# A change to a kernel

A Trainium2 kernel in raw Bass. Each change is traced through the code before it is run; then its result is given, and at the end why.

## The inputs

From the reference program:

~~~python
D_MODEL = 1024
BATCH = 1
SEQ = 1024
DEPTH = 1
CHUNK = 64
Q_BLOCK = 128
NORM_EPS = 1e-6
GDN_HEADS = 4
GDN_HEAD_DIM = 128
GDN_WIDTH = GDN_HEADS * GDN_HEAD_DIM
CONV_WIDTH = 4
MLA_HEADS = 8
MLA_NOPE_DIM = 64
MLA_ROPE_DIM = 32
MLA_V_DIM = 64
MLA_Q_RANK = 256
MLA_KV_RANK = 128
MLA_WIDTH = MLA_HEADS * MLA_V_DIM
ROPE_THETA = 10000.0
MIX_WIDTH = GDN_WIDTH + MLA_WIDTH
D_FF = 4 * D_MODEL
IN_SIZES = (GDN_WIDTH, GDN_WIDTH, GDN_WIDTH, GDN_WIDTH, GDN_HEADS, GDN_HEADS,
            MLA_Q_RANK, MLA_KV_RANK, MLA_ROPE_DIM)
IN_WIDTH = 4 * GDN_WIDTH + 2 * GDN_HEADS + MLA_Q_RANK + MLA_KV_RANK + MLA_ROPE_DIM
CONV_WIDTH_2 = 512
CONV_GROUPS = 8
CONV_TAPS = 3
N_HEADS = 8
HEAD_DIM = 64
ATTN_WIDTH = N_HEADS * HEAD_DIM
D_FF_2 = 4 * D_MODEL
N_MOD = 6
EPS = 1e-6
IN_COLS = 3 * CONV_WIDTH_2 + 3 * ATTN_WIDTH + 2 * D_MODEL
_drawn_inputs = setup_inputs
def setup_inputs(seed=0):
    out = dict(first_inputs(seed))
    for name, value in second_inputs(seed + 1).items():
        if name != "x":
            out[name + "_2"] = value
    return out
def setup_inputs(seed=0):
    import zlib
    import numpy as np
    out = dict(_drawn_inputs(seed))
    spreads = {}
    factors = {'q_norm': 3.555,
     'b_ada_2': 5.437,
     'g_post_mix_2': 4.236,
     'g_pre_mlp_2': 4.196,
     'g_post_mlp_2': 4.137}
    for name, (base, spread) in spreads.items():
        noise = np.random.default_rng([zlib.crc32(name.encode()), seed]).standard_normal(out[name].shape)
        drawn = base * np.exp(spread * noise) if base else spread * noise
        out[name] = __import__('jax').numpy.asarray(drawn.astype(out[name].dtype))
    for name, factor in factors.items():
        out[name] = (out[name] * factor).astype(out[name].dtype)
    return out
~~~

## The kernel

This version passes the check below. Parts that the changes do not touch are left out, as marked.

~~~python
import math
from contextlib import ExitStack
import concourse.bass as bass
import numpy as np
from concourse import mybir
F32 = mybir.dt.float32
F32R = mybir.dt.float32r
I32 = mybir.dt.int32
ALU = mybir.AluOpType
ACT = mybir.ActivationFunctionType
AX_X = mybir.AxisListType.X
P = 128
D = 1024
SEQ = 1024
NT = SEQ // P
KD = D // P
HALF = 512
EPS = 1e-6
D_FF = 4 * D
GDN_HEADS = 4
# ... lines 21 to 37 left out
GDN_PANELS = 3 * GDN_HEADS
# ... lines 39 to 96 left out
def gdn_blocks():
    return [(h, c, g) for h in range(2) for c in range(2) for g in range(2)]
def gdn_half(g):
    return slice(g * CHUNK, (g + 1) * CHUNK)
MLA_PAIRS = MLA_HEADS // 2
MLA_CHUNKS = 6
MLA_STEPS = (0, 1, 3, 4, 5, 7)
MLA_BANKS = (1, 3, 1, 3, 7, 7)
MLA_FIRST_BANKS = (7, 0, 1, 2, 3, 6)
MLA_FIRST_FEATS = (2, 4, 4, 4, 5, 6)
LAT_GROUPS = ((0, 0), (1, 0), (0, 1), (1, 1), (2, 0), (2, 1), (3, 0), (3, 1))
LAT_BANKS = (7, 0, 1, 2, 3, 6, 4, 5)
V_BANKS = (4, 5, 7, 0, 1, 2, 3, 6)
def mla_chunk_count(i, n):
    return MLA_CHUNKS * i + n + 1 if i < 2 else (MLA_CHUNKS + 2) * i - 3 + n + 1 + (1 if n >= 2 else 0)
def mla_sum_count(i, half):
    if half == 0:
        return (MLA_CHUNKS + 2) * i + 13 if i < MLA_PAIRS - 1 else (MLA_CHUNKS + 2) * MLA_PAIRS - 1
    return mla_chunk_count(i + 2, 1) + 1 if i < MLA_PAIRS - 2 else (MLA_CHUNKS + 2) * MLA_PAIRS - (2 if i == MLA_PAIRS - 2 else 0)
def lagged(i, before, s, lag, items):
    if s >= lag:
        return i, s - lag
    return None if before is None else (before, items + s - lag)
TWO_PI = 2 * math.pi
TWO_PI_MID = math.floor((TWO_PI - 6.28125) * 2 ** 21) / 2 ** 21
TWO_PI_PARTS = (6.28125, TWO_PI_MID, TWO_PI - 6.28125 - TWO_PI_MID)
ROUND = 1.5 * 2.0 ** 23
PI_BELOW = 3.1415925
C_ID, C_ONES, C_CSUM, C_STRICT, C_CHUNK = 0, 128, 256, 384, 512
LEVELS = (1, 2, 4, 8, 16, 32)
C_LEVEL = 640
C_ID64 = C_LEVEL + CHUNK * len(LEVELS)
C_CSUM64 = C_ID64 + CHUNK
C_KEYCAP = C_CSUM64 + CHUNK
C_FREQ = C_KEYCAP + P
C_SIGN = C_FREQ + 1
C_QUARTER = C_SIGN + 1
C_QUARTER_ANGLE = C_QUARTER + 1
N_CONST = C_QUARTER_ANGLE + 1
V_MIXPRE, V_FFNPRE, V_QN, V_KVN, V_CONV = 0, 8, 16, 18, 19
V_GPREMIX2 = V_CONV + CONV_W * GDN_PANELS
V_GPREMLP2 = V_GPREMIX2 + KD
V_CONV2 = V_GPREMLP2 + KD
N_VEC = V_CONV2 + CONV2_TAPS * (CONV2 // P)
N_BADA = N_MOD * KD
N_VEC2 = N_BADA + KD
def constants():
    c = np.zeros((P, N_CONST), np.float32)
    r, k = np.arange(P)[:, None], np.arange(P)[None, :]
    same = r // CHUNK == k // CHUNK
    c[:, C_ID:C_ID + P] = r == k
    c[:, C_ONES:C_ONES + P] = 1.0
    c[:, C_CSUM:C_CSUM + P] = same & (r <= k)
    c[:, C_STRICT:C_STRICT + P] = same & (k < r)
    c[:, C_CHUNK:C_CHUNK + P] = same
    for n, s in enumerate(LEVELS):
        c[:, C_LEVEL + n * CHUNK:C_LEVEL + (n + 1) * CHUNK] = ((k[:, :CHUNK] // s) % 2 == 1) & (r % CHUNK // s == k[:, :CHUNK] // s - 1)
    c[:, C_KEYCAP:C_KEYCAP + P] = np.where(k < r, 0.0, SB_MASKED)
    c[:, C_ID64:C_ID64 + CHUNK] = r % CHUNK == k[:, :CHUNK]
    c[:, C_CSUM64:C_CSUM64 + CHUNK] = r % CHUNK <= k[:, :CHUNK]
    j = np.arange(ROPE // 2)
    freq = (ROPE_THETA ** (-2.0 * j / ROPE)).astype(np.float32)
    c[:, C_FREQ] = np.tile(freq, 8)
    c[0:2 * ROPE, C_SIGN] = 1.0
    c[2 * ROPE:P, C_SIGN] = np.tile(np.repeat([-1.0, 1.0], ROPE // 2), 2)
    c[0:2 * ROPE, C_QUARTER] = 0.25
    c[0:2 * ROPE, C_QUARTER_ANGLE] = 0.25 * TWO_PI
# ... lines 164 to 181 stand in the diff
    def start(self, sp):
        sp.wait_ge(self.split_done, self.SLOTS + self.base)
    def start_split(self, pool):
        pool.wait_ge(self.used, self.SLOTS + self.base)
    def behind(self, n0, j, first, slots):
        return first if isinstance(n0, int) and n0 + j < slots else slots
    def load(self, sp, n0, j, view, src):
        r = j % self.nraw
        sp.wait_ge(self.split_done, n0 + (self.SLOTS + self.base + j - self.behind(n0, j, self.first_raw, self.nraw) + 1))
        sp.sem_inc(self.carrier, 1)
        sp.dma_start(view(self.raw[r]), src).then_inc(self.raw_full[r], 16)
    def split(self, pool, n0, trips, j, width=1024):
        r, s = j % self.nraw, j % self.nslab
        pool.wait_ge(self.raw_full[r], trips * 16 + (self.fills[r] * 16 + 16))
        pool.wait_ge(self.used, n0 + (self.SLOTS + self.base + j - self.behind(n0, j, self.first_slab, self.nslab) + 1))
        pool.sem_inc(self.carrier, 1)
        pool.tensor_scalar(self.hi[s][:, 0:width], self.raw[r][:, 0:width], 1.0, 0.0, ALU.mult, ALU.add)\
            .then_inc(self.hi_done, 1)
        pool.wait_ge(self.hi_done, n0 + (self.base + j + 1))
        pool.tensor_tensor(self.lo[s][:, 0:width], self.raw[r][:, 0:width], self.hi[s][:, 0:width].bitcast(F32),
                           ALU.subtract).then_inc(self.split_done, 1)
    def ready(self, pe, n0, j):
        pe.wait_ge(self.split_done, n0 + (self.SLOTS + self.base + j + 1))
    def panel_done(self, eng, n0, j):
        eng.wait_ge(self.used, n0 + (self.SLOTS + self.base + j + 1))
class Chain:
    def __init__(self, eng, s):
        self.eng, self.s, self.base, self.n = eng, s, 0, 0
    def link(self, ins):
        ins.then_inc(self.s, 1)
        self.n += 1
        self.eng.wait_ge(self.s, self.base + self.n)
    def loop(self, i, per):
        self.start = self.base + self.n
        self.base, self.n, self.per = self.start + i * per, 0, per
    def end(self, trips):
        assert self.n == self.per, (self.n, self.per)
        self.base, self.n = self.start + trips * self.per, 0
def two_blocks(nc, d, out):
    ctx = ExitStack()
    with ctx:
        sems = {}
        def sem(name):
            if name not in sems:
                sems[name] = ctx.enter_context(nc.semaphore(name))
            return sems[name]
        SB0 = 16512
        def sb(name, kb, shape, dt=F32):
            t = nc.alloc_sbuf_tensor_at(name, list(shape), dt, offset=SB0 + int(kb * 1024))
            return t
        consts = sb("consts", 0, [P, N_CONST])
        vec = sb("vec_cols", 6.75, [P, N_VEC])
        vec2 = sb("vec2_cols", 7.25, [P, N_VEC2])
        mod = sb("mod_cols", 7.53125, [P, N_BADA])
        ssq = sb("ssq", 7.75, [P, NT])
        rstd = sb("rstd", 7.78125, [P, NT])
        mean_sq = sb("mean_sq", 7.8125, [P, NT])
        scale2 = sb("scale2_cols", 7.84375, [P, 2 * KD])
        half_neg = sb("minus_half", 7.90625, [P, 64])
        ident = consts[:, C_ID:C_ID + P]
        ones = consts[:, C_ONES:C_ONES + P]
        raws = [sb(f"raw{r}", 9 + 4 * r, [P, 1024]) for r in range(4)]
        slab_hi = [sb(f"slab_hi{s}", 25 + 8 * s, [P, 1024], F32R) for s in range(4)]
        slab_lo = [sb(f"slab_lo{s}", 29 + 8 * s, [P, 1024], F32R) for s in range(4)]
        acc = sb("acc", 57, [P, NT, D])
        act_lo = sb("act_lo", 89, [P, KD, SEQ], F32R)
        act_hi = sb("act_hi", 121, [P, KD, SEQ], F32R)
        resid = sb("resid", 153, [P, NT, D])
        norm_tmp = [sb(f"norm_tmp{i}", 199 + 2 * i, [P, HALF]) for i in range(4)]
        junk = [sb(f"squares_junk{i}", 189 + 4 * i, [P, D]) for i in range(2)]
        junk_relu = sb("squares_junk_relu", 201, [P, D])
        junk_ffn = [sb(f"squares_junk_ffn{i}", 121 + 4 * i, [P, D]) for i in range(2)]
        x_tok = sb("x_tok", 121, [P, NT, D])
        in_hi = sb("in_hi", 57, [P, KD, SEQ], F32R)
        in_lo = sb("in_lo", 89, [P, KD, SEQ], F32R)
        qkv = sb("qkv_feat", 121, [P, GDN_PANELS, SEQ])
        gate = sb("gate_tok", 169, [P, NT, GDN_W])
        lat = sb("lat_tok", 185, [P, NT, TAIL_W + ROPE])
        gate_tanh = [sb(f"gate_tanh{i}", 203 + 2 * i, [P, HALF]) for i in range(2)]
        out_norm_row = sb("out_norm_row", 49, [P, P])
        xpad = sb("conv_in", 199.25, [P, SEQ + CONV_W - 1])
        conv_y = sb("conv_y", 49, [P, SEQ])
        conv_t = sb("conv_tanh", 53, [P, SEQ])
        ss_gdn = sb("ss_gdn", 203.5, [P, NT, GDN_PANELS])
        vec_rows = sb("vec_rows", 185, [P, P])
        vec2_rows = sb("vec2_rows", 185.5, [P, P])
        mix = sb("mix_tok", 57, [P, NT, GDN_W])
        o_f = sb("mla_out_feat", 73, [P, MLA_PAIRS, SEQ])
        cq_f = sb("cq_feat", 89, [P, 2, SEQ])
        ckv_f = sb("ckv_feat", 97, [P, SEQ])
        trig = sb("rope_trig", 21, [P, SEQ])
        v_t = sb("v_tok", 101, [P, NT, MLA_HEADS, V_DIM])
        rope_t = sb("rope_tmp", 117, [P, SEQ])
# ... lines 275 to 286 stand in the diff
        lat_ms = sb("lat_ms", 204.3125, [P, 2 * NT])
        lat_rstd = sb("lat_rstd", 204.375, [P, 2 * NT])
        pos_i = sb("pos_i", 53, [P, SEQ], I32)
        ang = sb("rope_ang", 49, [P, SEQ])
        turns = sb("rope_turns", 53, [P, SEQ])
        def small(name, slot):
            return sb(name, 205.5 + 0.125 * slot, [P, NT, GDN_HEADS])
        g_tok = sb("g_by_token", 205.5, [P, 6 * NT, GDN_HEADS])
        g_cum, g_rk, g_eps, g_eg, g_cd, g_cv = [g_tok[:, n * NT:(n + 1) * NT, :] for n in range(6)]
        g_arg, g_exp, g_sp, g_la, g_beta, g_tot, g_ekd, g_bk = [
            small(n, 6 + i) for i, n in enumerate(
                ["g_arg", "g_exp", "g_softplus", "g_log_a", "g_beta", "g_total", "g_exp_tail", "g_beta_rk"])]
        g_blk = sb("g_by_block", 198, [P, 6, NT, GDN_BLOCKS])
        G_CUM, G_KEY, G_EPS, G_EG, G_CD, G_CV = range(6)
        g_u = sb("g_exp_plus_1", 204.5, [P, NT, GDN_HEADS])
        a_log_b = sb("a_log_bc", 207.375, [P, GDN_HEADS])
        dt_b = sb("dt_bias_bc", 207.40625, [P, GDN_HEADS])
        ea_b = sb("exp_a_log", 207.4375, [P, GDN_HEADS])
        def head_tile(name, kb):
            return sb(name, kb, [P, GDN_HEADS, P])
        def tile_pair(name, kb):
            return [head_tile(f"{name}{a}", kb + 2 * a) for a in range(2)]
        def blocks(name, kb):
            return [sb(f"{name}{a}", kb + a, [P, GDN_BLOCKS, CHUNK]) for a in range(2)]
        k_w, v_b, u_s, w_t, k_d, o_i = (tile_pair(n, kb) for n, kb in (
            ("k_w", 25), ("v_b", 29), ("u", 41), ("w_T", 45), ("k_dec", 49), ("o_inter", 53)))
        e_d, a_t, m_s, t_f = ([blocks(f"{n}{x}_", kb + 2 * x) for x in range(2)]
                              for n, kb in (("decay", 89), ("a_T", 93), ("a_level", 97), ("t_inv", 101)))
        t_r = [blocks(f"t_inv_T{x}_", 105 + 2 * x) for x in range(3)]
        y_s, p_t = blocks("level_y", 111), blocks("p_T", 113)
        def t_home(i):
            return (0, 2, 1)[i % 3]
        def t_slot(i, n):
            return (t_home(i), t_home(i - 1) if i else 1)[n % 2]
        state = tile_pair("state", 115)
        v_n = sb("v_new", 119, [P, 2, P])
        s_dec, o_s, o_sq, o_n = (head_tile(n, kb) for n, kb in (
            ("state_dec", 187), ("o_tok", 192), ("o_sq", 194), ("o_normed", 196)))
        e_last = sb("exp_g_last", 204.5, [P, NT, 2, GDN_HEADS])
        o_ss = sb("o_ss", 189, [P, GDN_BLOCKS])
        o_ms = sb("o_ms", 189.03125, [P, GDN_BLOCKS])
        o_rstd = sb("o_rstd", 189.0625, [P, GDN_BLOCKS])
        hid_hi = sb("hid_hi", 185, [P, 2, SEQ], F32R)
        hid_lo = sb("hid_lo", 193, [P, 2, SEQ], F32R)
        relu_t = [sb(f"relu{i}", 201 + 2 * i, [P, HALF]) for i in range(2)]
        relu_sq = sb("relu_sq", 205, [P, HALF])
        mixt_hi = sb("mixt_hi", 89, [P, KD, SEQ], F32R)
        mixt_lo = sb("mixt_lo", 121, [P, KD, SEQ], F32R)
        mix_post_row = sb("mix_post_row", 185, [P, D])
        ffn_post_row = sb("ffn_post_row", 21, [P, D])
        gate_rows = [sb(f"gate_row{i}", 17 + 4 * i, [P, D]) for i in range(2)]
        ada = [sb(f"w_ada{i}", 17 + 4 * i, [P, KD, P]) for i in range(2)]
        cg_t = sb("c_gate", 193, [P, SEQ])
        conv2_y = sb("conv2_y", 197, [P, SEQ])
        vpad = sb("conv2_in", 203, [P, SEQ + CONV2_TAPS - 1])
        y_hi = sb("conv2_out_hi", 57, [P, CONV2_PANELS, SEQ], F32R)
        y_lo = sb("conv2_out_lo", 73, [P, CONV2_PANELS, SEQ], F32R)
        merged = sb("merged_feat", 153, [P, KD, SEQ])
        conv_gate = [sb(f"conv_gate{i}", 185 + 4 * i, [P, SEQ]) for i in range(2)]
        v2 = sb("v2_tok", 185, [P, NT, SB_HEADS, SB_DIM])
        q2 = [sb(f"q2_feat{i}", kb, [P, SEQ]) for i, kb in enumerate((17, 81))]
        k2 = [sb(f"k2_feat{i}", kb, [P, SEQ]) for i, kb in enumerate((21, 85))]
        sb_rest = [sb(f"sb_rest{i}", kb, [P, SEQ]) for i, kb in enumerate((41, 77))]
        sb_w = [sb(f"sb_weights{i}", kb, [P, w]) for i, (kb, w) in enumerate(((73, HALF), (75, HALF), (49, SEQ), (53, SEQ)))]
        sb_at = [sb(f"sb_weights_t{i}", kb, [P, HALF]) for i, kb in enumerate((201, 203, 205, 45))]
        o2 = sb("o2_feat", 57, [P, CONV2_PANELS, SEQ])
        o2_hi = sb("o2_feat_hi", 73, [P, CONV2_PANELS, SEQ], F32R)
        o2_lo = sb("o2_feat_lo", 185, [P, CONV2_PANELS, SEQ], F32R)
        attn_gate = [sb(f"attn_gate{i}", 57 + 4 * i, [P, SEQ]) for i in range(2)]
        attn_part = [sb(f"attn_part{i}", 65 + 4 * i, [P, SEQ]) for i in range(2)]
# ... lines 357 to 363 stand in the diff
        R6 = Ring(sem, 2 * KD, raws, slab_hi, slab_lo, R5)
        R7 = Ring(sem, 4, raws, slab_hi, slab_lo, R6)
        R8 = Ring(sem, SB_HEADS, raws[:2], slab_hi[:2], slab_lo[:2], R7)
        R9 = Ring(sem, 2 * KD, raws, slab_hi, slab_lo, R8)
        R10 = Ring(sem, 16, raws[:2], slab_hi, slab_lo, R9)
        R11 = Ring(sem, 4 * FFN_STEPS, raws[:2], slab_hi, slab_lo, R10)
        MERGE_GATES = ((6, 0), (0, 2))
        MERGE_PROJS = ((2, 4), (4, 6))
        EARLY, LATE = range(NT // 2), range(NT // 2, NT)
        FFN_NORMS = [("ffn_post", 0), ("ffn_post", 1), ("ffn_post", 2), ("n3", 0), ("n3", 1), ("ffn_post", 3), ("n3", 2), ("ffn_post", 4),
                     ("n3", 3), ("ffn_post", 5), ("ffn_post", 6), ("ffn_post", 7), ("n3", 4), ("n3", 5), ("n3", 6), ("n3", 7)]
        NORM_ORDER = [("n1", t) for t in range(NT)]
        for halves in (("mix_post", "n2"), None, ("mix_post2", "n4")):
            NORM_ORDER += [(tag, t) for part in (EARLY, LATE) for tag in halves for t in part] if halves else FFN_NORMS
        NORM_ORDER += [("ffn_post2", t) for t in range(NT)]
        NORM_AT = {key: n for n, key in enumerate(NORM_ORDER)}
        TURNS = {"n1": 0, "mixt": 16, "n2": 24, "n3": 40, "n4": 56}
        SCALES = ["n1", "n2", "n3", "n4"]
        def turn_bank(tag, h, k):
            return 4 * h + k % 4
        SHIFTED = ["n3", "n4"]
        x1_spill = nc.dram_tensor("x1_spill", [NT, P, D], F32, kind="Internal").ap()
        w_in2 = d["w_in_2"][0].rearrange("(k p) n -> p k n", p=P)
        w_pc = d["w_proj_conv_2"][0].rearrange("(k p) n -> p k n", p=P)
        w_pa = d["w_proj_attn_2"][0].rearrange("(k p) n -> p k n", p=P)
        w_out2 = d["w_out_2"][0].rearrange("(k p) n -> p k n", p=P)
        w_up2 = d["w_mlp_in_2"][0].rearrange("(k p) n -> p k n", p=P)
        w_ada = d["w_ada_2"][0].rearrange("(k p) n -> p k n", p=P)
        w_in = d["w_in"][0].rearrange("(k p) n -> p k n", p=P)
        w_out = d["w_out"][0].rearrange("(k p) n -> p k n", p=P)
        w_up = d["w_up"][0].rearrange("(k p) n -> p k n", p=P)
        w_down = d["w_down"][0].rearrange("(s p) n -> s p n", p=P)
        w_down2 = d["w_mlp_out_2"][0].rearrange("(s p) n -> s p n", p=P)
        x_tiles = d["x"][0].rearrange("(t p) d -> t p d", p=P)
        T_COLS = [(GATE_COL, HALF), (TAIL_COL, TAIL_W)]
        def mix_pre_gain(k):
            return vec[:, V_MIXPRE + k:V_MIXPRE + k + 1]
        def half_view(n):
            return lambda raw: raw[:, 0:2 * n].rearrange("p (j n) -> p j n", j=2)
        def panel_view(raw):
            return raw[:, :].rearrange("p (k n) -> p k n", n=P)
        block = ctx.enter_context(nc.Block())
        @block.sync
        def _(sp):
            def x_load(t):
                sp.dma_start(x_tok[:, t, :], x_tiles[t]).then_inc(sem(f"x_in{t}"), 16)
            def token_slab(m):
                (col, n), j = T_COLS[m // 4], m % 4
                R1.load(sp, 0, m, half_view(n), w_in[:, 2 * j:2 * j + 2, col:col + n])
            for t in EARLY:
                x_load(t)
            sp.dma_start(consts[:], d["consts"]).then_inc(sem("consts_in"), 16)
            for name, row, n in (("mix_pre_norm", V_MIXPRE, KD), ("ffn_pre_norm", V_FFNPRE, KD), ("q_norm", V_QN, 2),
                                 ("kv_norm", V_KVN, 1), ("g_pre_mix_2", V_GPREMIX2, KD),
                                 ("g_pre_mlp_2", V_GPREMLP2, KD)):
                sp.dma_start(vec_rows[row:row + n, :], d[name][0].rearrange("(k p) -> k p", p=P))\
                    .then_inc(sem("vec_in"), 16)
            sp.dma_start(vec_rows[V_CONV:V_CONV + CONV_W * GDN_PANELS, :],
                         d["conv_w"][0].rearrange("w (k p) -> (w k) p", p=P)).then_inc(sem("vec_in"), 16)
            sp.dma_start(vec_rows[V_CONV2:N_VEC, :],
                         d["conv_w_2"][0].rearrange("w (k p) -> (w k) p", p=P)).then_inc(sem("vec_in"), 16)
            sp.dma_start(vec2_rows[0:N_BADA, :], d["b_ada_2"][0].rearrange("(k p) -> k p", p=P))\
                .then_inc(sem("vec_in"), 16)
            sp.dma_start(vec2_rows[N_BADA:N_VEC2, :], d["c_2"][0].rearrange("(k p) -> k p", p=P))\
                .then_inc(sem("vec_in"), 16)
            token_slab(0)
            for t in LATE:
                x_load(t)
            for m in range(1, 4):
                token_slab(m)
            sp.dma_start(a_log_b[:], d["a_log"][0].partition_broadcast(P)).then_inc(sem("gdn_vec_in"), 16)
            sp.dma_start(dt_b[:], d["dt_bias"][0].partition_broadcast(P)).then_inc(sem("gdn_vec_in"), 16)
            sp.dma_start(out_norm_row[:], d["gdn_out_norm"][0].partition_broadcast(P)).then_inc(sem("gdn_vec_in"), 16)
# ... lines 437 to 447 stand in the diff
                if i == 1:
                    R2.panel_done(sp, 0, GDN_PANELS - 1)
                    sp.dma_start(w_kv[:], d["w_kv_up"][0]).then_inc(sem("w_kv_in"), 16)
                if i:
                    sp.wait_ge(sem("mla_proj"), mla_chunk_count(i - 1, MLA_CHUNKS - 1))
                for h in range(2):
                    c, r, x = (2 * i + h) * DQK, h * ROPE, 2 * ROPE + h * ROPE
                    parts = ((wq_nope[:, :, h * NOPE:(h + 1) * NOPE], w_q_up[:, :, c:c + NOPE]),
                             (wq_rope[:, :, r:r + ROPE], w_q_up[:, :, c + NOPE:c + DQK]),
                             (wq_rope[:, :, x:x + half], w_q_up[:, :, c + NOPE + half:c + DQK]),
                             (wq_rope[:, :, x + half:x + ROPE], w_q_up[:, :, c + NOPE:c + NOPE + half]),
                             (wk[:, h * NOPE:(h + 1) * NOPE], d["w_kv_up"][0][:, (2 * i + h) * P:(2 * i + h) * P + NOPE]))
                    for dst, src in parts:
                        sp.dma_start(dst, src).then_inc(sem("mla_w_in"), 16)
            def projection_load(ring, w, m):
                c, j = m // 4 % 2, m % 4
                ring.load(sp, 0, m, half_view(HALF), w[:, 2 * j:2 * j + 2, c * HALF:(c + 1) * HALF])
            sp.wait_ge(sem("kk_prod"), 2)
            for m in range(16):
                projection_load(R3, w_out, m)
                if m == 3:
                    sp.wait_ge(sem("gdn_out_done"), NT)
                    for t in range(NT):
                        sp.dma_start(resid[:, t, :], x_tiles[t]).then_inc(sem(f"x_in{t}"), 16)
                    sp.dma_start(mix_post_row[:], d["mix_post_norm"][0].partition_broadcast(P)).then_inc(sem("post_gain_in"), 16)
            def ffn_loads(ring, up, down):
                with sp.Fori(0, FFN_STEPS) as i:
                    for j in range(2):
                        ring.load(sp, 4 * i, j, panel_view, up[:, :, bass.ds((2 * i + j) * P, P)])
                    for j in range(2):
                        ring.load(sp, 4 * i, 2 + j, lambda raw: raw[:, :], down[2 * i + j])
            ffn_loads(R4, w_up, w_down)
            def w2_panel(col, j):
                return w_in2[:, :, bass.ds(col + j * P, P)]
            def conv_loads(i, slabs=range(3)):
                for j in slabs:
                    R5.load(sp, 3 * i, j, panel_view, w2_panel(CONV2_ORDER[j] * CONV2, i))
            conv_loads(0, range(2))
            sp.wait_ge(sem("ada_used"), N_MOD * KD + 2)
            conv_loads(0, range(2, 3))
            with sp.Fori(0, CONV2_PANELS - 1) as i:
                conv_loads(i + 1)
            def merge_loads(ring, gate_col, proj, i, slabs=range(4)):
                for j in slabs:
                    if j < 2:
                        ring.load(sp, 4 * i, j, panel_view, w2_panel(gate_col, 2 * i + j))
                    else:
                        ring.load(sp, 4 * i, j, lambda raw: raw[:, 0:HALF].rearrange("p (k n) -> p k n", n=P),
                                  proj[:, :, bass.ds((2 * i + j - 2) * P, P)])
            sp.wait_ge(sem("resid_done"), 2 * NT)
            merge_loads(R6, IN2_GA, w_pc, 0)
            with sp.Fori(0, KD // 2 - 1) as i:
                merge_loads(R6, IN2_GA, w_pc, i + 1)
            for j in range(4):
                R7.load(sp, 0, j, half_view(HALF), w_in2[:, 2 * j:2 * j + 2, IN2_V:IN2_V + HALF])
            with sp.Fori(0, SB_HEADS // 2) as i:
                R8.load(sp, 2 * i, 0, panel_view, w2_panel(IN2_Q, i))
                R8.load(sp, 2 * i, 1, panel_view, w2_panel(IN2_K, i))
            merge_loads(R9, IN2_GB, w_pa, 0, range(2))
            sp.wait_ge(sem("sb_o_done"), SB_HEADS + 2)
            merge_loads(R9, IN2_GB, w_pa, 0, range(2, 4))
            with sp.Fori(0, KD // 2 - 1) as i:
                merge_loads(R9, IN2_GB, w_pa, i + 1)
            for m in range(16):
                projection_load(R10, w_out2, m)
            ffn_loads(R11, w_up2, w_down2)
            out_tiles = out[0].rearrange("(t p) d -> t p d", p=P)
            for t in range(NT):
                sp.wait_ge(sem("resid_done"), 3 * NT + t + 1)
                sp.dma_start(out_tiles[t], resid[:, t, :]).then_inc(sem("out_stored"), 16)
            sp.wait_ge(sem("out_stored"), NT * 16)
        @block.gpsimd
        def _(pool):
            R1.credit(pool)
            pool.sem_inc(sem("conv_done"), 1)
            pool.sem_inc(sem("conv_in_done"), 2)
            pool.sem_inc(sem("ss_gdn_done"), 2)
            for name, credit in (("proj_read", 1), ("mla_o_done", 1),
                                 ("mla_exp_done", 2)):
                pool.sem_inc(sem(name), credit)
            pool.sem_inc(sem("ffn_hid"), FFN_CREDIT)
            for name, credit in (("kk_prod", 1), ("o_taken", 1), ("o_ss_done", 1), ("ada_used", 2), ("ada_read", 1), ("c2_cg_read", 1), ("c2_v_done", 1), ("c2_y_done", 1),
                                 ("m_gate_read", 2), ("m_done", 2), ("sb_o_done", 2)):
                pool.sem_inc(sem(name), credit)
            pch = Chain(pool, sem("pool_chain"))
            pch.link(pool.memset(half_neg[:], -0.5))
            def norm_rstd(tag, tiles):
                for t in tiles:
                    n, col = NORM_AT[tag, t], slice(t, t + 1)
                    pool.wait_ge(sem("norm_sq_done"), n + 1)
                    pool.tensor_scalar(mean_sq[:, col], ssq[:, col], 1.0 / D, EPS, ALU.mult, ALU.add)\
                        .then_inc(sem("norm_mean_done"), 1)
                    pool.wait_ge(sem("norm_mean_done"), n + 1)
                    pool.tensor_tensor(rstd[:, col], mean_sq[:, col], half_neg[:, 0:1], ALU.pow)\
                        .then_inc(sem("norm_rstd_done"), 1)
            norm_rstd("n1", EARLY)
            for m in range(8):
# ... lines 545 to 551 stand in the diff
            pool.tensor_scalar(lat_ms[:, 0:NT], lat_ss[:, 0:NT], 1.0 / Q_RANK, EPS, ALU.mult, ALU.add)
            pch.link(pool.tensor_scalar(lat_ms[:, NT:], lat_ss[:, NT:], 1.0 / KV_RANK, EPS, ALU.mult, ALU.add))
            pool.tensor_tensor(lat_rstd[:], lat_ms[:], half_neg[:, 0:2 * NT], ALU.pow).then_inc(sem("lat_rstd_done"), 1)
            with pool.Fori(0, GDN_PANELS // 3 - 1) as i:
                for j in range(3):
                    R2.split(pool, 3 * i + 3, i + 1, j)
            pool.wait_ge(sem("ss_gdn_done"), 2 * GDN_HEADS + 3)
            pool.tensor_scalar(g_eps[:], ss_gdn[:, :, 1:1 + GDN_HEADS], EPS * P * P, 4 * EPS * EPS * P * P, ALU.mult, ALU.add)\
                .then_inc(sem("qk_norm_done"), 1)
            pch.link(pool.tensor_scalar(g_rk[:], ss_gdn[:, :, 1 + GDN_HEADS:1 + 2 * GDN_HEADS], 1.0, 4 * EPS,
                                        ALU.mult, ALU.add))
            expo = half_neg[:, 0:NT * GDN_HEADS].rearrange("p (t h) -> p t h", h=GDN_HEADS)
            pool.tensor_tensor(g_rk[:], g_rk[:], expo, ALU.pow).then_inc(sem("qk_norm_done"), 1)
            def each_block(mask):
                return consts[:, mask:mask + CHUNK].unsqueeze(1).broadcast_to([P, GDN_BLOCKS, CHUNK])
            def gdn_levels(i, n):
                for a in range(2):
                    if i or n >= 3:
                        pool.wait_ge(sem("y_prod"), 10 * i + (2 * (n - 3) + a + 1))
                    pool.wait_ge(sem("a_t_done"), 2 * i + a + 1)
                    pool.tensor_tensor(m_s[(n + i) % 2][a][:], a_t[i % 2][a][:], each_block(C_LEVEL + n * CHUNK), ALU.mult)\
                        .then_inc(sem("level_done"), 1)
            def gdn_decayed_state(i, k):
                a, c = k // 2, k % 2
                pool.wait_ge(sem("state_done"), 4 * i + k + 1)
                pool.tensor_tensor(s_dec[:], state[c][:], e_last[:, 2 * i + a, c, :].unsqueeze(2).broadcast_to([P, GDN_HEADS, P]),
                                   ALU.mult).then_inc(sem("s_dec_done"), 1)
            def gdn_out_rstd(i, a):
                pool.wait_ge(sem("o_ss_done"), 2 * i + a + 2)
                pool.sem_inc(sem("wait_carrier"), 1)
                pool.tensor_tensor(o_ms[:], o_ss[:], g_blk[:, G_EPS, 2 * i + a, :], ALU.add).then_inc(sem("o_ms_done"), 1)
                pool.wait_ge(sem("o_ms_done"), 2 * i + a + 1)
                pool.tensor_tensor(o_rstd[:], o_ms[:], half_neg[:, 0:GDN_HEADS], ALU.pow).then_inc(sem("o_rstd_done"), 1)
            def gdn_pair(i):
                last = i == GDN_PAIRS - 1
                if i == 0:
                    gdn_levels(i, 1)
                gdn_levels(i, 2)
                for n in range(1, 5):
                    if i:
                        gdn_decayed_state(i - 1, n - 1)
                    if n >= 2:
                        gdn_levels(i, n + 1)
                    if n == 1:
                        for a in range(2):
                            pool.tensor_tensor(e_d[i % 2][a][:], e_d[i % 2][a][:], each_block(C_CSUM64), ALU.mult)\
                                .then_inc(sem("p_decay_done"), 1)
                    if i and n == 4:
                        gdn_out_rstd(i - 1, 0)
                if i:
                    gdn_out_rstd(i - 1, 1)
                if not last:
                    gdn_levels(i + 1, 1)
            pool.wait_ge(sem("e_last_done"), 2)
            pool.wait_ge(sem("g_scales_done"), 2)
            for i in range(GDN_PAIRS):
                gdn_pair(i)
            for k in range(3):
                gdn_decayed_state(GDN_PAIRS - 1, k)
                if k == 0:
                    R3.start_split(pool)
                    pool.wait_ge(sem("wu_prod"), 4 * GDN_PAIRS)
                    R3.split(pool, 0, 0, 0)
            for a in range(2):
                gdn_out_rstd(GDN_PAIRS - 1, a)
                if a == 0:
                    R3.split(pool, 0, 0, 1)
            pool.wait_ge(sem("o_prod"), 2 * GDN_PAIRS)
            def ffn_splits(ring, i, slabs):
                for j in slabs:
                    ring.split(pool, 4 * i, (4 // ring.nraw) * i + j // ring.nraw, j)
            def projection_splits(ring, following, post, pre, first=0):
                for m in range(first, 12):
                    ring.split(pool, 0, m // ring.nraw, m)
                norm_rstd(post, EARLY)
                norm_rstd(pre, EARLY)
                for m in range(12, 16):
                    ring.split(pool, 0, m // ring.nraw, m)
# ... lines 630 to 671 left out
        def _(pe):
# ... lines 673 to 732 left out
            token_chunk(R1, 0, HALF, in_hi, in_lo, late_half, sem("gate_prod"))
            token_chunk(R1, 4, TAIL_W, in_hi, in_lo, lambda t: pe.wait_ge(sem("gate_silu"), t + 1), sem("tail_prod"))
            pe.wait_ge(sem("lat_done"), NT)
            def gdn_panel(i, j):
                p = 3 * i + j
                R2.ready(pe, 3 * i, j)
                pe.wait_ge(sem("conv_in_done"), p + 1)
                b = 2 * j
                panel(R2.hi[j], R2.lo[j], in_hi, in_lo, (b, b + 1), KD, (sem("panel_half"), R2.used))
# ... lines 742 to 747 left out
            with pe.Fori(0, GDN_PANELS // 3 - 1) as i:
# ... lines 749 to 758 left out
            gdn_panel(GDN_PANELS // 3 - 1, 0)
# ... lines 760 to 762 left out
            for j in range(1, 3):
                gdn_panel(GDN_PANELS // 3 - 1, j)
            pe.wait_ge(sem("lat_norm_done"), 1)
            pe.wait_ge(sem("e_last_done"), 2)
            for (kind, h), b in zip(LAT_GROUPS, LAT_BANKS):
                c0, m = ((LAT_CQ, P), (LAT_CQ + P, P), (LAT_CKV, P), (LAT_KR - ROPE, 3 * ROPE))[kind]
                if b == 6:
                    pe.wait_ge(sem("ss_gdn_done"), GDN_PANELS + 2)
                elif b < 6:
                    pe.wait_ge(sem("conv_in_done"), GDN_PANELS + b // 2)
# ... lines 773 to 775 left out
            def mla_project(i, n):
# ... lines 777 to 786 left out
                if n < 4:
                    w = (wq_nope, wq_rope)[n // 2]
                    for k in range(2):
                        mm = pe.matmul(out, w[:, k, :], cq_f[:, k, cols], start=(k == 0), stop=(k == 1))
                else:
                    mm = pe.matmul(out, wk[:], ckv_f[:, cols], start=True, stop=True)
# ... lines 793 to 803 left out
                pe.wait_ge(sem("mla_exp_done"), SB_ITEMS * i + s + 1)
# ... lines 805 to 809 left out
            def mla_turn(i, s):
                pe.wait_ge(sem("mla_exp_done"), SB_ITEMS * i + s + 3)
                for n, g in enumerate(sb_groups(s)):
                    if SB_GROUPS * i + g >= 2:
                        pe.wait_ge(sem("mla_pt_done"), SB_GROUPS * i + g - 1)
# ... lines 815 to 817 left out
                    mm.then_inc(sem("mla_turned"), 1)
            def mla_outputs(i, t):
                if t % 4 == 0 and 2 * i + t // 4:
                    pe.wait_ge(sem("mla_o_copied"), 2 * i + t // 4)
                pe.wait_ge(sem("mla_pt_done"), SB_GROUPS * i + sb_groups(2 * t + 1)[-1] + 1)
                for b in range(t + 1):
                    for h in range(2):
                        pt = probs_t[sb_groups(2 * t + h)[b // 4] % 4]
                        mm = pe.matmul(ps[h * V_DIM:(h + 1) * V_DIM, 6, t % 4 * P:(t % 4 + 1) * P], v_t[:, b, 2 * i + h, :],
                                       pt[:, b % 4 * P:(b % 4 + 1) * P], start=(b == 0), stop=(b == t))
                mm.then_inc(sem("mla_pv"), 1)
            def mla_sums(i, half):
# ... lines 830 to 835 left out
                for t in range(4):
                    for h in range(2):
                        rec = sm_rec[:, h, 4 * half + t:4 * half + t + 1].broadcast_to([P, V_DIM])
# ... lines 839 to 862 left out
            for t, b in enumerate(V_BANKS):
# ... lines 864 to 1151 left out
            def conv_step(i, first):
                for j, free in enumerate(("c2_cg_read", "c2_v_done", "c2_y_done")):
# ... lines 1154 to 1222 left out
            def sb_turn(i, s):
                pe.wait_ge(sem("sb_arg_done"), SB_ITEMS * i + s + 1)
                for n, g in enumerate(sb_turns(s)):
# ... lines 1226 to 1294 left out
        def _(act):
# ... lines 1296 to 1326 left out
            for h, tiles in enumerate((EARLY, LATE)):
# ... lines 1328 to 1336 left out
            for t in range(NT):
                if t < NT - 1:
                    act.wait_ge(sem("gate_prod"), t + 1)
                else:
                    R1.panel_done(act, 0, 3)
# ... lines 1342 to 1344 left out
            for t in range(NT):
                if t < NT - 1:
                    act.wait_ge(sem("tail_prod"), t + 1)
                else:
                    R1.panel_done(act, 0, 7)
# ... lines 1350 to 1367 left out
            def conv_panel(i, j):
# ... lines 1369 to 1374 left out
                R2.panel_done(act, 3 * i, j)
# ... lines 1376 to 1391 left out
            with act.Fori(0, GDN_PANELS // 3 - 1) as i:
# ... lines 1393 to 1404 left out
            conv_panel(GDN_PANELS // 3 - 1, 0)
# ... lines 1406 to 1409 left out
            conv_panel(GDN_PANELS // 3 - 1, 1)
            conv_panel(GDN_PANELS // 3 - 1, 2)
# ... lines 1412 to 1418 left out
            def mla_exp(i, s, before):
# ... lines 1420 to 1423 left out
                    act.wait_ge(sem("mla_turned"), SB_GROUPS * slot[0] + (sb_groups(slot[1])[-1] + 1))
                act.activation(probs[s % SB_SLOTS][:, 0:n], ps[:, 2 * h:2 * h + 2, :].rearrange("p b n -> p (b n)")[:, 0:n],
                               ACT.Exp, bias=sm_neg[:, h, t:t + 1], scale=scale, accum_out=sm_sum[:, h, t:t + 1])\
                    .then_inc(sem("mla_exp_done"), 1)
            def mla_probs_out(i, s):
                for n, g in enumerate(sb_groups(s)):
                    w = min(4, s // 2 + 1 - 4 * n) * P
                    act.wait_ge(sem("mla_turned"), SB_GROUPS * i + g + 1)
                    if SB_GROUPS * i + g >= 4:
                        act.wait_ge(sem("mla_pv"), sb_group_tile(SB_GROUPS * i + g - 4) + 1)
                    act.copy(probs_t[g % 4][:, 0:w], ps[:, 4 + g % 2, 0:w]).then_inc(sem("mla_pt_done"), 1)
            def mla_out(i, half):
                act.wait_ge(sem("mla_pv"), NT * i + 4 * half + 4)
# ... lines 1437 to 1451 left out
            for t, b in enumerate(V_BANKS):
# ... lines 1453 to 1534 left out
            def out_projection(ring, run, post, pre, scale, bias=None):
                def take(half, c, t):
                    if t < 3:
                        act.wait_ge(sem("mixed_prod"), 12 * run + 3 * (2 * half + c) + t + 1)
                    else:
                        ring.panel_done(act, 0, 8 * half + 4 * c + 3)
# ... lines 1541 to 1565 left out
            def ffn_hidden(ring, run, i, q):
# ... lines 1567 to 1569 left out
                else:
                    ring.panel_done(act, 4 * i, j)
# ... lines 1572 to 1623 left out
            with act.Fori(0, CONV2_PANELS) as i:
                R5.panel_done(act, 3 * i, 0)
# ... lines 1626 to 1629 left out
            def merge_gates(ring, run, gates):
                with act.Fori(0, KD // 2) as i:
                    for j in range(2):
                        ring.panel_done(act, 4 * i, j)
# ... lines 1634 to 1637 left out
            for t in range(NT):
                if t < NT - 1:
                    act.wait_ge(sem("v2_prod"), t + 1)
                else:
                    R7.panel_done(act, 0, 3)
# ... lines 1643 to 1645 left out
            def sb_take_projection(i, n):
                j, h = n // 2, n % 2
                if h == 0:
                    act.wait_ge(sem("panel_half"), 2 * i + (GDN_PANELS + j + 1))
                else:
                    R8.panel_done(act, 2 * i, j)
# ... lines 1652 to 1669 left out
            def sb_weights_out(i, s):
                for n, g in enumerate(sb_turns(s)):
# ... lines 1672 to 1706 left out
            act.wait_ge(R9.split_done, R9.SLOTS + R9.base + R9.total)
            for run, gain in enumerate(("g_post_mix_2", "g_post_mlp_2")):
                act.dma_start(gate_rows[run][:], d[gain][0].partition_broadcast(P)).then_inc(sem("post_gain_in"), 16)
            R9.panel_done(act, 0, 2 * KD - 3)
# ... lines 1711 to 1731 left out
        def _(dve):
# ... lines 1733 to 1752 left out
            for h, tiles in enumerate((EARLY, LATE)):
# ... lines 1754 to 1825 left out
            def conv_panel(i, j):
                p = 3 * i + j
                dve.wait_ge(sem("conv_in_done"), p + 3)
                def tap(w):
                    return vec[:, bass.ds(V_CONV + w * GDN_PANELS + p, 1)]
# ... lines 1831 to 1845 left out
            with dve.Fori(0, GDN_PANELS // 3 - 1) as i:
# ... lines 1847 to 1849 left out
                ch.end(GDN_PANELS // 3 - 1)
            dve.wait_ge(sem("cumsum_done"), 2)
            dve.tensor_tensor(g_ekd[:], g_tot[:], g_cum[:], ALU.subtract).then_inc(sem("g_tail_done"), 1)
            for j in range(3):
                conv_panel(GDN_PANELS // 3 - 1, j)
# ... lines 1855 to 1867 left out
            def mla_max(i, s):
# ... lines 1869 to 1873 left out
                ch.link(dve.tensor_reduce(sm_max[:, h, t:t + 1], z[:, 0:n], AX_X, ALU.max))
                dve.tensor_scalar(sm_neg[:, h, t:t + 1], sm_max[:, h, t:t + 1], -scale, None, ALU.mult)\
                    .then_inc(sem("mla_max_done"), 1)
            def mla_rec(i, half):
                dve.wait_ge(sem("mla_exp_done"), SB_ITEMS * i + 8 * half + 8 + 2)
                return dve.reciprocal(sm_rec[:, :, 4 * half:4 * half + 4], sm_sum[:, :, 4 * half:4 * half + 4])
# ... lines 1880 to 2052 left out
            for h, tiles in enumerate((EARLY, LATE)):
# ... lines 2054 to 2071 left out
            def ffn_sums(ring, run, tag, row):
# ... lines 2073 to 2080 left out
                def add(i, g):
# ... lines 2082 to 2084 left out
                    else:
                        ring.panel_done(dve, 4 * i, 3)
# ... lines 2087 to 2146 left out
            def modulation_scales():
                dve.wait_ge(sem("ada_read"), FFN_STEPS + 1)
                ch.link(dve.tensor_tensor(mod[:], mod[:], vec2[:, 0:N_BADA], ALU.add))
                for n, (gain, col) in enumerate(((V_GPREMIX2, KD), (V_GPREMLP2, 4 * KD))):
# ... lines 2151 to 2157 left out
            with dve.Fori(0, CONV2_PANELS) as i:
# ... lines 2159 to 2161 left out
                R5.panel_done(dve, 3 * i, 1)
# ... lines 2163 to 2169 left out
                R5.panel_done(dve, 3 * i, 2)
# ... lines 2171 to 2179 left out
            with dve.Fori(0, KD // 2) as i:
                for j in range(2):
                    R6.panel_done(dve, 4 * i, 2 + j)
# ... lines 2183 to 2218 left out
            def attn_merge(i, j):
                p = 2 * i + j
                R9.panel_done(dve, 4 * i, 2 + j)
# ... lines 2222 to 2236 left out
            R9.panel_done(dve, 0, 2 * KD - 3)
# ... lines 2238 to 2253 left out
            for h, tiles in enumerate((EARLY, LATE)):
# ... lines 2255 to 2257 left out
def kernel(**inputs):
# ... lines 2259 to 2262 left out
    for name, value in list(inputs.items()) + [("consts", constants())]:
# ... lines 2264 to 2270 left out
~~~

## The check

Each version is built for the chip and then run in the instruction-level simulator with its race detector on. The run must end, and the outputs must be finite and agree with the reference within bounds. A version can fail by a data race, a semaphore race, a deadlock, NaN or inf, wrong values, a read of memory that it has not written, or a refusal by the build. The simulator fills memory that was never written with NaN and refuses most reads of bytes that still belong to an earlier tile.

## Change 1, to the kernel above

~~~diff
--- before.py
+++ after.py
@@ -164,18 +164,20 @@
     return c
 class Ring:
     SLOTS = 4
-    def __init__(self, sem, total, raws, his, los, after=None):
+    def __init__(self, sem, total, raws, his, los, after=None, order=range(SLOTS)):
         self.raw, self.hi, self.lo = raws, his, los
         self.nraw, self.nslab, self.total = len(raws), len(his), total
-        self.raw_full = [sem(f"w_raw_full{r}") for r in range(self.SLOTS)]
+        self.raw_full = [sem(f"w_raw_full{r}") for r in order]
         self.carrier = sem("wait_carrier")
         self.hi_done, self.split_done, self.used = sem("w_hi_done"), sem("w_split_done"), sem("w_slab_used")
         self.base = after.base + after.total if after else 0
         self.first_raw = min(self.nraw, after.nraw) if after else self.nraw
         self.first_slab = min(self.nslab, after.nslab) if after else self.nslab
-        self.fills = after.fills_after if after else [0] * self.SLOTS
-        self.fills_after = [self.fills[r] + (len(range(r, total, self.nraw)) if r < self.nraw else 0)
-                            for r in range(self.SLOTS)]
+        filled = after.fills_after if after else [0] * self.SLOTS
+        self.fills = [filled[r] for r in order]
+        self.fills_after = list(filled)
+        for n, r in enumerate(order[:self.nraw]):
+            self.fills_after[r] += len(range(n, total, self.nraw))
     def credit(self, eng):
         eng.sem_inc(self.split_done, self.SLOTS)
         eng.sem_inc(self.used, self.SLOTS)
@@ -275,12 +277,12 @@
         q_f = [[sb(f"q_feat{x}{h}", kb, [P, SEQ]) for h, kb in enumerate(kbs)] for x, kbs in enumerate(((57, 29), (185, 189)))]
         k_f = [[sb(f"k_feat{x}{h}", kb, [P, SEQ]) for h, kb in enumerate(kbs)] for x, kbs in enumerate(((61, 33), (193, 45)))]
         probs = [sb(f"probs{i}", kb, [P, SEQ]) for i, kb in enumerate((9, 13, 17, 25))]
-        probs_t = [sb(f"probs_t{i}", kb, [P, HALF]) for i, kb in enumerate((41, 43, 199.25, 201.25))]
-        wq_nope = sb("wq_nope", 37, [P, 2, P])
-        wq_rope = sb("wq_rope", 38, [P, 2, P])
-        wk = sb("wk_pair", 39, [P, P])
+        probs_t = [sb(f"probs_t{i}", kb, [P, HALF]) for i, kb in enumerate((37, 39, 199.25, 201.25))]
+        wq_nope = sb("wq_nope", 41, [P, 2, P])
+        wq_rope = sb("wq_rope", 42, [P, 2, P])
+        wk = sb("wk_pair", 43, [P, P])
         w_kv = sb("w_kv_all", 45, [P, 1024])
-        sm_max, sm_neg, sm_sum, sm_rec = [sb(n, 40 + 0.0625 * x, [P, 2, NT])
+        sm_max, sm_neg, sm_sum, sm_rec = [sb(n, 44 + 0.0625 * x, [P, 2, NT])
                                           for x, n in enumerate(("sm_max", "sm_neg", "sm_sum", "sm_rec"))]
         lat_junk = [sb(f"lat_junk{i}", 199.25 + 1.5 * i, [P, Q_RANK + KV_RANK]) for i in range(2)]
         lat_ss = sb("lat_ss", 204.25, [P, 2 * NT])
@@ -357,7 +359,9 @@
         diag = sb("gate_diag", 203, [P, KD, P])
         ps = ctx.enter_context(nc.psum_tensor("ps", [P, 8, HALF], F32))
         R1 = Ring(sem, 8, raws[:3], slab_hi[:3], slab_lo[:3])
-        R2 = Ring(sem, GDN_PANELS, raws[:3], slab_hi[:3], slab_lo[:3], R1)
+        turned_on = (2, 0, 1)
+        R2 = Ring(sem, GDN_PANELS, [raws[r] for r in turned_on], [slab_hi[r] for r in turned_on],
+                  [slab_lo[r] for r in turned_on], R1, (*turned_on, 3))
         R3 = Ring(sem, 16, raws, slab_hi, slab_lo, R2)
         R4 = Ring(sem, 4 * FFN_STEPS, raws[:2], slab_hi, slab_lo, R3)
         R5 = Ring(sem, 3 * CONV2_PANELS, raws[:3], slab_hi[:3], slab_lo[:3], R4)
@@ -437,11 +441,10 @@
             sp.dma_start(pos_i[:], d["positions"][0].partition_broadcast(P)).then_inc(sem("pos_in"), 16)
             for m in range(4, 8):
                 token_slab(m)
-            R2.start(sp)
             with sp.Fori(0, GDN_PANELS // 3) as i:
                 for j in range(3):
                     R2.load(sp, 3 * i, j, panel_view, w_in[:, :, bass.ds((3 * i + j) * P, P)])
-            R2.panel_done(sp, 0, GDN_PANELS - 2)
+            R2.panel_done(sp, 0, GDN_PANELS - 3)
             w_q_up = d["w_q_up"][0].rearrange("(k p) n -> p k n", p=P)
             half = ROPE // 2
             for i in range(MLA_PAIRS):
@@ -545,7 +548,6 @@
                 R1.split(pool, 0, m // R1.nraw, m, 2 * T_COLS[m // 4][1])
                 if m == 0:
                     norm_rstd("n1", LATE)
-            R2.start_split(pool)
             for j in range(3):
                 R2.split(pool, 0, 0, j)
             pool.wait_ge(sem("lat_sq_done"), 2 * NT)
~~~

### Trace

1. The diff, in order.
 - `Ring.__init__` gains `order`. It permutes which `w_raw_full` semaphore each ring slot uses, and rebuilds `fills` and `fills_after`.
 - `probs_t[0..1]` move from 41/43 KiB to 37/39. `wq_nope`, `wq_rope` and `wk` move from 37/38/39 to 41/42/43. The four `sm_*` columns move from 40 to 44.
 - `R2` takes raws, `slab_hi` and `slab_lo` in order (2, 0, 1), with `order` (2, 0, 1, 3).
 - SP loses `R2.start(sp)`. Its wait before the first MLA weights becomes `GDN_PANELS - 3`.
 - Pool loses `R2.start_split(pool)`.

2. Construction. `order=range(SLOTS)` is a default evaluated in the class scope, where `SLOTS` exists, and a range can be sliced. R1 has total 8 over 3 slots, so its loads go to slots 0,1,2,0,1,2,0,1 and `fills_after` is [3,3,2,0]. R2: `self.fills = [filled[r] for r in order]` gives [2,3,3,0], beside `raw_full` = semaphores 2,0,1,3. The counts and the semaphores are permuted alike. R2 adds `len(range(n, 12, 3))` = 4 to slots 2, 0 and 1, so `fills_after` is [7,7,6,0], and R3 starts from the true fill count of each buffer.

3. `R2.start(sp)` waited for `split_done >= 12`, meaning every R1 split. What now holds the first R2 load off raw2? In the `Fori`, `n0` is not an int, so `behind` gives 3. For i=0, j=0 the wait is 4+8+0-3+1 = 10, which is R1 splits 0 to 5. Raw2 was last filled by R1 load 5. For j=1 it is 11, and raw0 was last read by split 6. For j=2 it is 12, and raw1 by split 7. A middle trip, panel 4 (i=1, j=1), waits 3+12+1-2 = 14, which covers R2 split 1, the previous user of raw0. The last, panel 11, waits 9+12+2-2 = 21, which covers split 8, the previous user of raw1. The rotation continues R1's own order exactly.

4. Could two DMAs be in flight on one raw semaphore, which the Trainium skill warns lets a wait be met by the wrong transfer? Load 0 of R2 increments `w_raw_full2` toward 48. It is issued after split 5 finished, and that split itself waited for 32. The pool then waits `trips*16 + fills[0]*16 + 16` = 48. For slot 1 of R2 (raw0) the wait is 64 after 48 from R1. Each semaphore has one fill outstanding.

5. Removing `start_split` drops `used >= 12`. `R2.split(pool, 0, 0, j)` still waits on `used`: n0 is the int 0 and `first_slab` is 3, giving 10, 11, 12. Panel 0 writes slab2, last read as R1 slab 5, sixth in use, and 4+6 = 10. Slabs 6 and 7 sit in slots 0 and 1, which PE may still be reading, and panel 0 does not touch them. The looped splits give 3+12-2 = 13 for panel 3, after panel 0 left slab2. `token_chunk` is left out; the printed users take `R1.panel_done(act, 0, 3)` and `(0, 7)` as ends of four slabs, and with only three slabs holding four in turn, use must run slab by slab.
 As for deadlock, the pool's largest wait here is still 12, and SP's is still 12. Nothing new is demanded of PE.

6. R2 consumers. `gdn_panel` reads `R2.hi[j]` and `R2.lo[j]`, and the split writes `self.hi[j % 3]`, the same rotated lists. `ready` and `panel_done` count panels, not buffers, so they are unaffected.

7. The MLA weight loads. `R2.panel_done(sp, 0, GDN_PANELS - 3)` is 4+8+9+1 = 22: panels 0 to 9 used. The destinations are 41–42, 42–43 and 43–43.5 KiB, all inside `slab_hi[2]` (41–45). Slab2 holds panels 0, 3, 6, 9. Panel 9 is its last reader, and its `used` increment rides on the second half of the panel. Panels 10 and 11 live in slab0 (25–33) and slab1 (33–41). The early load therefore meets no live slab. `w_kv` at 45–49 is `slab_lo[2]` and waits for panel 11, more than it needs.

8. The moved scratch. `probs_t` at 37–39 and 39–41 is `slab_lo[1]`, now read last by panel 11. It is written by ACT in `mla_probs_out` after `mla_turned`, which a PE matmul raises after all `gdn_panel` calls; the skill states that matmuls start and complete in program order. `sm_*` take 64 bytes each from 44 KiB, up to 44.25, clear of `wk` ending at 43.5. `k_f` at 33–37 and 45–49 and `q_f` at 29–33 do not meet either region. `k_f[0][1]` and `q_f[0][1]` are filled from later PE results, after panel 11 on PE.

9. R3 keeps the default order, so does its first wait still fit? Base is 20 and `first_raw` is 3. Load 0 waits 4+20+0-3+1 = 22, R2 splits 0 to 9. Raw0, however, is now last read by split 10 (panel 10 has j=1). Taken alone, that wait is one short. SP order closes it: at `i == 1` SP executed `R2.panel_done(sp, 0, GDN_PANELS - 1)`, which is 24, so every panel had been split and used, and the R3 loads come later, after `kk_prod`. The slab side has the same shortfall for slab0, with `used >= 22`. There `R3.start_split(pool)` waits for 24 before the first R3 split.

10. After MLA, GDN's `u` occupies 41–45, where the weights and `sm_*` now stand; earlier `probs_t` stood in its lower tiles. Could `u` be written while `sm_rec` or `wk` is live? `wk` is last read by the last projections. `sm_rec` is read by PE in `mla_sums`, which follows `mla_rec` and therefore the exponentials. The `u` tiles derive from PE products (`wu_prod`) that follow six inverse levels in buffers at 93–111 KiB, overlapping `v_t`. The GDN issue lines on PE are left out, so the exact order of the final sums is not printed; nothing printed puts the products before them. In the other direction, `probs_t` at 37–41 is overwritten by R3's slab1, whose split stands in pool order behind `wu_prod` at 4·`GDN_PAIRS`.

11. Weighing. The change continues the ring's rotation across R1 and R2, and the scratch map is turned to match the new last-used slab. The riskiest new access is the early MLA weight DMA into 41–43.5 KiB while panels 10 and 11 run; `used >= 22` with panel 9 as slab2's last tenant closes it. The R3 first wait, now short by one, is covered by `used >= 24` on both SP and Pool. The remaining doubt lies in the unprinted GDN ordering against `sm_rec`. The forecast is a pass.

Verdict before the run: it passes the check (chance of passing: 88 in 100).

### Result

The version passed the check. It also gave the right result on a Trainium2 chip.

## Why change 1 passed

A near version failed with a data race:

~~~text
RaceCondition: Single-core race (core 0)
WRITE(probs_t1_118) without proper synchronization with prior op READ(sm_neg_126) which is Activation instruction #157, but this WRITE is only synchronized with Activation instructions through #153.
Prior Instruction I-11441 : ACT Activation wait:S[mla_turned]>=4 out=[dt.float32@probs3_116_set:[[1024, 128], [1, 512]], dt.float32@sm_sum_127_set+11:[[16, 128], [1, 1]]] in=[dt.float32@ps_set+1024:[[4096, 128], [1, 512]], dt.float32@sm_neg_126_set+11:[[16, 128], [1, 1]], 0.10206207261596575, 0] func=ActivationFunctionType.Exp  update:S[mla_exp_done]++1
[cut]
~~~

From that version to this one:

~~~diff
--- before.py
+++ after.py
@@ -283,5 +283,5 @@
         wk = sb("wk_pair", 43, [P, P])
         w_kv = sb("w_kv_all", 45, [P, 1024])
-        sm_max, sm_neg, sm_sum, sm_rec = [sb(n, 40 + 0.0625 * x, [P, 2, NT])
+        sm_max, sm_neg, sm_sum, sm_rec = [sb(n, 44 + 0.0625 * x, [P, 2, NT])
                                           for x, n in enumerate(("sm_max", "sm_neg", "sm_sum", "sm_rec"))]
         lat_junk = [sb(f"lat_junk{i}", 199.25 + 1.5 * i, [P, Q_RANK + KV_RANK]) for i in range(2)]
~~~

The easiest place to break is the packing of the MLA scratch. The change moves `probs_t[1]` to 39 KiB with shape `[P, HALF]`, so it takes 39 to 41 KiB. The four `sm_*` tiles are 64 bytes each. The line that keeps this right is `sb(n, 44 + 0.0625 * x, [P, 2, NT])`: they stand at 44 to 44.25 KiB, above `wk`, which ends at 43.5, and below `w_kv` at 45.

The near version left them at 40 to 40.25, inside `probs_t[1]`. Its message names that pair: a write of `probs_t1` against the read of `sm_neg` by the Exp instruction I-11441. The prior read is Activation #157, while the write was synchronized only through #153. In the code, `mla_probs_out` waits for `mla_turned` and, for reuse, `mla_pv`; neither covers every Exp that reads the softmax columns. `sm_sum` also stays live until `mla_rec`, so a copy of 384 or more columns would overwrite it (not run to values). The old kernel had `probs_t` at 41 and 43, which kept 40 free.

The other risk is the earlier weight load. `used >= 22` means panels 0 to 9 are finished, and panel 9 is the last in slab 2, which holds 41 to 45. These rules come from the code; the conflict comes from the message.

The trace in hindsight. The forecast was right. Step 8 decided it, by placing `probs_t` at 37 to 41 KiB and `sm_*` at 44 to 44.25; step 7 closed the early weights with 22. Step 11 ranks the weight DMA as the riskiest access, while the near version broke on the scratch columns.

Step 10 is false in "earlier `probs_t` stood in its lower tiles": at 41 and 43, 2 KiB each, it filled all of `u`, 41 to 45.

Steps 5 and 10 rested on left-out lines, `token_chunk` and the GDN order on PE. The passing check settles for the simulator that `u` does not race with `sm_rec` or `wk`; the chip run gave the right result.

To carry over. When a change moves scratch tiles by hand-written offsets, list the byte range of each moved tile against every small tile still live beside it. Then check that the waits before the write cover the small tile's readers too.
